# A change to a kernel

A Trainium2 kernel in Tile. Each change is traced through the code before it is run; then its result is given, and at the end why.

## The inputs

From the reference program:

~~~python
D_MODEL = 2048
BATCH = 1
SEQ = 256
DEPTH = 1
CHUNK = 64
Q_BLOCK = 128
ATT_HEADS = 4
ATT_HEAD_DIM = 128
ATT_V_DIM = 2 * ATT_HEAD_DIM
ATT_WIDTH = ATT_HEADS * ATT_V_DIM
ROPE_THETA = 10000.0
CONV_CH = D_MODEL - ATT_WIDTH
CONV_WIDTH = 31
QK_COLS = ATT_HEADS * 2 * ATT_HEAD_DIM
IN_COLS = 2 * QK_COLS + ATT_WIDTH + 2 * CONV_CH
MIX_WIDTH = ATT_WIDTH + CONV_CH
FFN_HIDDEN = int(math.ceil(8 * D_MODEL / 3 / 256) * 256)
EPS = 1e-6
LN_EPS = 1e-5
kernel_name = "hybrid_diffattn_conformerconv_block"
_drawn_inputs = setup_inputs
def setup_inputs(seed: int = 0) -> dict:
    key = jax.random.key(seed)
    ks = jax.random.split(key, 20)
    f32 = jnp.float32
    L = DEPTH
    d = ATT_HEAD_DIM
    nrm = lambda k, shape, s: jax.random.normal(k, shape, f32) * s
    return {
        "x": jax.random.normal(ks[0], (BATCH, SEQ, D_MODEL), f32),
        "norm1_g": 1.0 + nrm(ks[1], (L, D_MODEL), 0.02),
        "w_in": nrm(ks[2], (L, D_MODEL, IN_COLS), D_MODEL ** -0.5),
        "q_norm_g": 1.0 + nrm(ks[3], (L, d), 0.02),
        "k_norm_g": 1.0 + nrm(ks[4], (L, d), 0.02),
        "lambda_q1": nrm(ks[5], (L, d), 0.1),
        "lambda_k1": nrm(ks[6], (L, d), 0.1),
        "lambda_q2": nrm(ks[7], (L, d), 0.1),
        "lambda_k2": nrm(ks[8], (L, d), 0.1),
        "subln_g": 1.0 + nrm(ks[9], (L, ATT_V_DIM), 0.02),
        "conv_w": nrm(ks[10], (L, CONV_WIDTH, 1, CONV_CH), CONV_WIDTH ** -0.5),
        "conv_b": nrm(ks[11], (L, CONV_CH), 0.02),
        "conv_ln_g": 1.0 + nrm(ks[12], (L, CONV_CH), 0.02),
        "conv_ln_b": nrm(ks[13], (L, CONV_CH), 0.02),
        "w_out": nrm(ks[14], (L, MIX_WIDTH, D_MODEL), MIX_WIDTH ** -0.5),
        "norm2_g": 1.0 + nrm(ks[15], (L, D_MODEL), 0.02),
        "w_gate": nrm(ks[16], (L, D_MODEL, FFN_HIDDEN), D_MODEL ** -0.5),
        "w_up": nrm(ks[17], (L, D_MODEL, FFN_HIDDEN), D_MODEL ** -0.5),
        "w_down": nrm(ks[18], (L, FFN_HIDDEN, D_MODEL), FFN_HIDDEN ** -0.5),
    }
def setup_inputs(seed=0):
    import zlib
    import numpy as np
    out = dict(_drawn_inputs(seed))
    spreads = {}
    factors = {'norm1_g': 2.857,
     'q_norm_g': 5.88,
     'k_norm_g': 5.66,
     'lambda_k2': 3.823,
     'subln_g': 5.333,
     'conv_b': 3.369,
     'conv_ln_g': 6.362,
     'conv_ln_b': 7.004,
     'norm2_g': 4.373}
    for name, (base, spread) in spreads.items():
        noise = np.random.default_rng([zlib.crc32(name.encode()), seed]).standard_normal(out[name].shape)
        drawn = base * np.exp(spread * noise) if base else spread * noise
        out[name] = __import__('jax').numpy.asarray(drawn.astype(out[name].dtype))
    for name, factor in factors.items():
        out[name] = (out[name] * factor).astype(out[name].dtype)
    return out
~~~

## The kernel

This version passes the check below.

~~~python
import math
from collections import deque
from contextlib import ExitStack
import numpy as np
import concourse.bass as bass
import concourse.tile as tile
from concourse import mybir
from concourse.masks import make_identity
from concourse._compat import with_exitstack
F32 = mybir.dt.float32
F32R = mybir.dt.float32r
AF = mybir.ActivationFunctionType
ALU = mybir.AluOpType
AX = mybir.AxisListType
P = 128
D = 2048
S = 256
NM = S // P
CHUNK = 64
H = 4
DH = 128
E = 2 * DH
CC = 1024
NCT = CC // P
W = 31
FF = 5632
KD = D // P
N = 512
EPS = 1e-6
LN_EPS = 1e-5
LAMBDA_INIT = 0.8 - 0.6 * math.exp(0.0)
THETA = 10000.0
MASKED = -3.0e38
ROWS = (("norm1_g", "g1", KD), ("norm2_g", "g2", KD), ("subln_g", "sg", 2),
        ("conv_b", "cb", NCT), ("conv_ln_g", "lg", NCT), ("conv_ln_b", "lb", NCT))
VECS = ("q_norm_g", "k_norm_g", "lambda_q1", "lambda_k1", "lambda_q2", "lambda_k2")
NR = sum(n for _, _, n in ROWS)
AT = {key: sum(n for _, _, n in ROWS[:i]) for i, (_, key, _) in enumerate(ROWS)}
NK = 2
WARM = (14, 5)
XPARTS = (range(0, 2), range(2, 4), range(4, 8), range(8, 12), range(12, 16))
CONV_BLOCKS = (1, 1, 2, 2, 2)
DEBUG = 1
AHEAD = 3
RAW_BUFS = 5
AUX = 4
HL_BUFS = 4
KTILE_US = 1.29
TAP_US = 0.396
CHAIN_US = 0.127
LO_US = 0.568
FGROUPS = (6, 5)
def rope_constants():
    inv = np.float32(THETA) ** (-np.arange(0, DH, 2, dtype=np.float32) / np.float32(DH))
    ang = np.arange(S, dtype=np.float32)[:, None] * inv[None, :].astype(np.float32)
    c, s = np.cos(ang), np.sin(ang)
    return np.ascontiguousarray(
        np.stack([np.concatenate([c, c], -1), np.concatenate([-s, s], -1)], 1).astype(np.float32)
    )
@with_exitstack
def tile_block(
    ctx: ExitStack,
    tc: tile.TileContext,
    x, w_in, conv_w, w_out, w_gate, w_up, w_down, gains, vecs, rope, out,
):
    nc = tc.nc
    PSUM = bass.MemoryType.PSUM
    act, dve, pool, pe, sp = nc.scalar, nc.vector, nc.gpsimd, nc.tensor, nc.sync
    const = ctx.enter_context(tc.tile_pool(name="const", bufs=1))
    lhs = ctx.enter_context(tc.tile_pool(name="lhs", bufs=KD))
    wp = ctx.enter_context(tc.tile_pool(name="wp", bufs=4))
    small = ctx.enter_context(tc.tile_pool(name="small", bufs=4))
    prestack = ExitStack()
    pre = prestack.enter_context(tc.tile_pool(name="pre", bufs=2))
    acc_ps = ctx.enter_context(tc.tile_pool(name="acc", bufs=4, space=PSUM))
    aux_ps = ctx.enter_context(tc.tile_pool(name="aux", bufs=AUX, space=PSUM))
    h = [const.tile([P, D], F32, tag=f"h{m}", name=f"h{m}") for m in range(NM)]
    ident = const.tile([P, P], F32, tag="ident", name="ident")
    make_identity(nc, ident)
    neghalf = const.tile([P, 8], F32, tag="neghalf", name="neghalf")
    pool.memset(neghalf, -0.5)
    def warm_up(n):
        warm = aux_ps.tile([P, N], F32, tag="aux", name="ps_warm")
        for _ in range(n):
            pe.transpose(warm[:, :P], ident, ident)
    warm_up(WARM[0])
    rows = const.tile([NR, P], F32, tag="rows", name="rows")
    act.dma_start(out=rows, in_=gains)
    act.copy(small.tile([P, 8], F32, tag="rsq", name="first"), neghalf)
    cols = const.tile([P, NR], F32, tag="cols", name="cols")
    def gain_columns():
        ps = aux_ps.tile([P, N], F32, tag="aux", name="ps_cols")
        pe.transpose(ps[:, :NR], rows, ident[:NR, :NR])
        act.copy(cols, ps[:, :NR])
    def col(key, k):
        return cols[:, AT[key] + k : AT[key] + k + 1]
    cw = const.tile([P, NCT, W], F32, tag="cw", name="cw")
    gcs = {}
    neg_lam = const.tile([P, 1], F32, tag="neg_lam", name="neg_lam")
    cw_rows = [pre.tile([W, N], F32, tag="va", name="cw_rows") for _ in range(CC // N)]
    rt = pre.tile([P, NM, 2, DH], F32, tag="vb", name="rt")
    gb = pre.tile([P, 2, DH], F32, tag="p1", name="gb")
    lamv = pre.tile([P, 4, DH], F32, tag="vc", name="lamv")
    def late_loads():
      for i in range(CC // N):
        sp.dma_start(out=cw_rows[i], in_=conv_w.rearrange("o w i c -> (o w i) c")[:, i * N : (i + 1) * N])
      for t, v in ((gb, vecs[:2]), (lamv, vecs[2:])):
        sp.dma_start(out=t, in_=v.rearrange("(o v) d -> o v d", o=1).to_broadcast(list(t.shape)))
      sp.dma_start(out=rt, in_=rope.rearrange("(m p) c d -> p m c d", p=P))
    def late_constants():
        late_loads()
        yield from lag(4)
        pw = aux_ps.tile([P, N], F32, tag="aux", name="ps_cw")
        for ct in range(NCT):
            pe.transpose(pw[:, ct * W : (ct + 1) * W], cw_rows[ct * P // N][:, ct * P % N : ct * P % N + P], ident[:W, :W])
        act.copy(cw.rearrange("p c w -> p (c w)"), pw[:, : NCT * W])
        while not normed:
            yield
        yield from lag(16)
        pool.tensor_scalar(cols[:, AT["sg"] : AT["sg"] + 2], cols[:, AT["sg"] : AT["sg"] + 2],
                           1.0 - LAMBDA_INIT, 0.0, ALU.mult, ALU.add)
        pool.tensor_scalar(gb[:, 0, :], gb[:, 0, :], 1.0 / math.sqrt(DH), 0.0, ALU.mult, ALU.add)
        hd = DH // 2
        for i, key in enumerate("qk"):
            for m in range(NM):
                t = const.tile([P, 2, DH], F32, tag=f"gcs{key}{m}", name=f"gcs{key}{m}")
                pool.tensor_tensor(t[:, 0, :], rt[:, m, 0, :], gb[:, i, :], ALU.mult)
                pool.tensor_tensor(t[:, 1, :hd], rt[:, m, 1, :hd], gb[:, i, hd:], ALU.mult)
                pool.tensor_tensor(t[:, 1, hd:], rt[:, m, 1, hd:], gb[:, i, :hd], ALU.mult)
                gcs[key, m] = t
        lp = pre.tile([P, 2, DH], F32, tag="att", name="lp")
        for i in range(2):
            pool.tensor_tensor(lp[:, i, :], lamv[:, 2 * i, :], lamv[:, 2 * i + 1, :], ALU.mult)
        yield from lag(4)
        dve.tensor_reduce(ls, lp, AX.X, ALU.add)
    ls = const.tile([P, 2], F32, tag="ls", name="ls")
    def negative_lambda():
        le = const.tile([P, 2], F32, tag="le", name="le")
        act.activation(le, ls, AF.Exp)
        pool.tensor_tensor(neg_lam, le[:, 1:2], le[:, 0:1], ALU.subtract)
        pool.tensor_scalar(neg_lam, neg_lam, 1.0, -LAMBDA_INIT, ALU.mult, ALU.add)
    def rsqrt_mean(dst, ss, n, eps):
        k = dst.shape[-1]
        t = small.tile([P, 8], F32, tag="rsq", name="rsq")
        pool.tensor_scalar(t[:, :k], ss, 1.0 / n, eps, ALU.mult, ALU.add)
        pool.tensor_tensor(dst, t[:, :k], neghalf[:, :k], ALU.pow)
    def lhs_pair(pfx, k):
        hi = lhs.tile([P, S], F32R, tag="lhi", name=f"{pfx}hi{k}")
        lo = lhs.tile([P, S], F32R, tag="llo", name=f"{pfx}lo{k}")
        return hi, lo
    def split_scaled(pair, src, scale):
        hi, lo = pair
        act.activation(hi, src, AF.Copy, scale=scale)
        dve.scalar_tensor_tensor(lo, src, scale, hi.bitcast(F32), ALU.mult, ALU.subtract)
    running = []
    def start(gen):
        running.append(gen)
    def resume():
        for g in list(running):
            if next(g, StopIteration) is StopIteration:
                running.remove(g)
    def lag(n):
        for _ in range(n):
            yield
    held = [0]
    def room(n, hold=0):
        while held[0] + n > AUX:
            yield
        held[0] += hold
    side = []
    credit = [0.0]
    turn = [0]
    def spend(us):
        credit[0] -= us
    def run_side():
        credit[0] = min(credit[0] + KTILE_US, KTILE_US)
        while side and credit[0] > 0:
            side_step()
    def side_step():
        two = side[:2]
        turn[0] += 1
        q = two[turn[0] % len(two)]
        spend(TAP_US if len(two) > 1 else TAP_US + CHAIN_US)
        q.popleft()()
        if not q:
            side.remove(q)
    chunks = []
    before = {}
    def block(w, cols, ks, xs, done=None, bkey=None, first=True, last=True, spare=False, cuts=()):
        ks = list(ks)
        cols = [(cols, N)] if isinstance(cols, int) else cols
        width = sum(n for _, n in cols)
        bkey = bkey if bkey is not None else ("b", len(chunks))
        i = 0
        cuts = list(cuts)
        while i < len(ks):
            part = ks[i : i + (cuts.pop(0) if cuts else NK * N // width)]
            i += len(part)
            chunks.append(dict(w=w, k0=part[0], nk=len(part), cols=cols, width=width, xs=xs, bkey=bkey,
                               first=part[0] == ks[0] and first, last=last and i == len(ks),
                               done=done if i == len(ks) else None, spare=spare))
    def split_chunk(w, k0, nk, cols, width, **_):
        view = lambda t: t.rearrange("p (k n) -> p k n", n=width)[:, :nk]
        raw = view(wp.tile([P, NK * N], F32, tag="raw", name="raw", bufs=RAW_BUFS))
        o = 0
        for c, n in cols:
            sp.dma_start(out=raw[:, :, o : o + n],
                         in_=w[k0 * P : (k0 + nk) * P, c : c + n].rearrange("(k p) n -> p k n", p=P))
            o += n
        hi = view(wp.tile([P, NK * N], F32R, tag="whi", name="whi", bufs=HL_BUFS))
        lo = view(wp.tile([P, NK * N], F32R, tag="wlo", name="wlo", bufs=HL_BUFS))
        act.copy(hi, raw)
        dve.tensor_tensor(lo, raw, hi.bitcast(F32), ALU.subtract)
        spend(LO_US * nk * width / N)
        return hi, lo
    def operand(xs, k):
        while (pair := xs(k)) is None:
            if DEBUG: print("late", k, len(side))
            while side:
                side_step()
            resume()
        return pair
    now=[0]
    def ev(*a):
        print('EV',now[0],*a,'held',held[0],'side',sum(len(q) for q in side))
    accs = {}
    def multiply(c, hi, lo):
        key = c["bkey"]
        if c["first"]:
            if c["spare"]:
                while held[0] + NM > AUX:
                    resume()
                held[0] += NM
                accs[key] = [aux_ps.tile([P, N], F32, tag="aux", name="acc") for _ in range(NM)]
            else:
                accs[key] = [acc_ps.tile([P, N], F32, tag="acc", name="acc") for _ in range(NM)]
        width = c["width"]
        ps = [t[:, :width] for t in accs[key]]
        nk = c["nk"]
        for j in range(nk):
            xhi, xlo = operand(c["xs"], c["k0"] + j)
            for m in range(NM):
                ms = slice(m * P, (m + 1) * P)
                pe.matmul(ps[m], xhi[:, ms], hi[:, j, :], start=c["first"] and j == 0, stop=False)
                pe.matmul(ps[m], xlo[:, ms], hi[:, j, :], start=False, stop=False)
        resume()
        run_side()
        for m in range(NM):
            ms = slice(m * P, (m + 1) * P)
            for j in range(nk):
                xhi, _ = operand(c["xs"], c["k0"] + j)
                pe.matmul(ps[m], xhi[:, ms], lo[:, j, :], start=False, stop=c["last"] and j == nk - 1)
        resume()
        run_side()
        if c["done"]:
            start(c["done"](ps))
    def run_chunks():
        ready = deque()
        n = len(chunks)
        i = 0
        for t in range(n):
            while i < min(n, t + 1 + lead(t)):
                if i in before:
                    before[i]()
                ready.append(split_chunk(**chunks[i]))
                i += 1
            now[0]=t
            multiply(chunks[t], *ready.popleft())
        while running:
            resume()
    xT = {}
    rstd1 = [const.tile([P, 1], F32, tag=f"rstd1_{m}", name=f"rstd1_{m}") for m in range(NM)]
    ss1 = [small.tile([P, D // N], F32, tag=f"ss1_{m}", name=f"ss1_{m}", bufs=1) for m in range(NM)]
    def square_sum(src, accum, **kw):
        junk = pre.tile([P, N], F32, tag="junk", name="junk", bufs=1)
        act.activation(junk[:, : src.shape[-1]], src, AF.Square, accum_out=accum, **kw)
    def x_load(ks):
        cs = slice(ks[0] * P, (ks[-1] + 1) * P)
        for m in range(NM):
            sp.dma_start(out=h[m][:, cs], in_=x[m * P : (m + 1) * P, cs])
    def x_part(ks):
        for k in ks:
            ps = aux_ps.tile([P, N], F32, tag="aux", name="ps_x")
            for m in range(NM):
                pe.transpose(ps[:, m * P : (m + 1) * P], h[m][:, k * P : (k + 1) * P], ident)
            xT[k] = lhs_pair("x", k)
            split_scaled(xT[k], ps[:, :S], col("g1", k))
    def x_rest():
        c = 0
        for part in XPARTS[1:]:
            x_part(part)
            yield
            yield
            if part[-1] % (N // P) == N // P - 1:
                for m in range(NM):
                    square_sum(h[m][:, c * N : (c + 1) * N], ss1[m][:, c : c + 1])
                c += 1
        for m in range(NM):
            ss = small.tile([P, 1], F32, tag="ss1", name="ss1")
            dve.tensor_reduce(ss, ss1[m], AX.X, ALU.add)
            rsqrt_mean(rstd1[m], ss, D, EPS)
        yield
        normed.append(True)
    normed = []
    NB = N // P
    HN = N // 2
    upad = [pre.tile([P, NB, S + W - 1], F32, tag=f"upad{b}", name=f"upad{b}", bufs=1) for b in range(CC // N)]
    for b in range(CC // N):
        pool.memset(upad[b][:, :, : W - 1], 0.0)
    y = pre.tile([P, NCT, S], F32, tag="y", name="y", bufs=1)
    def glu_done(c0, nc_, ps):
        ev('glu_done',c0)
        w = nc_ * P
        while not normed:
            yield
        yield
        sig = []
        for m in range(NM):
            sig.append(pre.tile([P, HN], F32, tag="p1", name="sig"))
            act.activation(sig[m][:, :w], ps[m][:, :w], AF.Sigmoid, scale=rstd1[m])
        yield from lag(2)
        us = []
        for m in range(NM):
            u = pre.tile([P, HN], F32, tag="wt", name="u", bufs=4)
            dve.scalar_tensor_tensor(u[:, :w], ps[m][:, w:], rstd1[m], sig[m][:, :w], ALU.mult, ALU.mult)
            us.append(u)
        spend(0.25)
        yield from lag(3)
        yield from room(1)
        pt = aux_ps.tile([P, 2, S], F32, tag="aux", name="ps_u")
        for j in range(nc_):
            for m in range(NM):
                pe.transpose(pt[:, j, m * P : (m + 1) * P], us[m][:, j * P : (j + 1) * P], ident)
        act.copy(upad[c0 // NB][:, c0 % NB : c0 % NB + nc_, W - 1 :], pt[:, :nc_])
        yield
        cts = range(c0, c0 + nc_)
        for ct in cts:
            act.activation(y[:, ct, :], upad[ct // NB][:, ct % NB, :S], AF.Identity,
                           bias=col("cb", ct), scale=cw[:, ct, :1])
            side.append(deque((lambda k=k, ct=ct: tap(k, ct)) for k in range(1, W)))
    def tap(k, ct):
        src = upad[ct // NB][:, ct % NB, k : k + S]
        wk = cw[:, ct, k : k + 1]
        dve.scalar_tensor_tensor(y[:, ct, :], src, wk, y[:, ct, :], ALU.mult, ALU.add)
        if k == W - 1:
            tapped[ct // NB] += 1
            if tapped[ct // NB] == NB:
                start(conv_back(ct // NB))
    tapped = [0, 0]
    ytok = {}
    stats = [small.tile([P, 2, dve.BN_STATS_DIM], F32, tag=f"stats{m}", name=f"stats{m}", bufs=1) for m in range(NM)]
    mixc = {}
    mixa = {}
    def conv_back(b):
        ev('conv_back',b)
        pts = []
        yield from room(2, 2)
        for m in range(NM):
            pt = aux_ps.tile([P, N], F32, tag="aux", name="ps_y")
            for i in range(NB):
                pe.transpose(pt[:, i * P : (i + 1) * P], y[:, b * NB + i, m * P : (m + 1) * P], ident)
            pts.append(pt)
        yield
        for m in range(NM):
            dve.bn_stats(stats[m][:, b, :], pts[m])
            yt = upad[b].rearrange("p c s -> p (c s)")[:, m * N : (m + 1) * N]
            act.copy(yt, pts[m])
            ytok[m, b] = yt
        held[0] -= 2
        spend(0.3)
        if b == 0:
            return
        yield
        lnr, lnb = [], []
        for m in range(NM):
            mv = small.tile([P, 2], F32, tag="mv", name="mv")
            dve.bn_aggr(mv, stats[m].rearrange("p a b -> p (a b)"))
            r = small.tile([P, 1], F32, tag="lnr", name="lnr")
            rsqrt_mean(r, mv[:, 1:2], 1.0, LN_EPS)
            nmr = small.tile([P, 1], F32, tag="lnb", name="lnb")
            pool.tensor_tensor(nmr, mv[:, 0:1], r, ALU.mult)
            pool.tensor_scalar(nmr, nmr, -1.0, 0.0, ALU.mult, ALU.add)
            lnr.append(r)
            lnb.append(nmr)
        yield
        yield
        for b in range(2):
            for m in range(NM):
                act.activation(ytok[m, b], ytok[m, b], AF.Identity, bias=lnb[m], scale=lnr[m])
            yield
        for b in range(2):
            for t in range(NB // 2):
                yield from room(1)
                pt = aux_ps.tile([P, 2, S], F32, tag="aux", name="ps_ln")
                for j in range(2):
                    i = 2 * t + j
                    for m in range(NM):
                        pe.transpose(pt[:, j, m * P : (m + 1) * P], ytok[m, b][:, i * P : (i + 1) * P], ident)
                for j in range(2):
                    ct = b * NB + 2 * t + j
                    z = pre.tile([P, S], F32, tag="z", name="z")
                    act.activation(z, pt[:, j, :], AF.Silu, bias=col("lb", ct), scale=col("lg", ct))
                    hi = pre.tile([P, S], F32R, tag="mchi", name=f"mchi{ct}", bufs=NCT)
                    lo = pre.tile([P, S], F32R, tag="mclo", name=f"mclo{ct}", bufs=NCT)
                    act.copy(hi, z)
                    dve.tensor_tensor(lo, z, hi.bitcast(F32), ALU.subtract)
                    mixc[ct] = (hi, lo)
                    ev('mixc',ct)
                spend(0.7)
                yield
    v_sb = [pre.tile([P, H * E], F32, tag=f"v{m}", name=f"v{m}", bufs=1) for m in range(NM)]
    qkT = {key: pre.tile([P, 2 * H, S], F32, tag=f"{key}T", name=f"{key}T", bufs=1) for key in "qk"}
    def qk_done(key, b, ps):
        ev('qk_done',key,b)
        for m in range(NM):
            yield
            start(qk_rows(key, b, m, ps[m]))
            yield
        if key == "q":
            while not all((k, b, m) in placed for k in "qk" for m in range(NM)):
                yield
            if b == 0:
                negative_lambda()
            for hd in (2 * b, 2 * b + 1):
                start(attend_scores(hd))
                yield from lag(4)
    placed = set()
    def qk_rows(key, b, m, ps):
        G = N // DH
        ss = small.tile([P, G], F32, tag="ssq", name="ssq")
        for j in range(G):
            square_sum(ps[:, j * DH : (j + 1) * DH], ss[:, j : j + 1], scale=rstd1[m])
        f = small.tile([P, G], F32, tag="fq", name="fq")
        rsqrt_mean(f, ss, DH, EPS)
        pool.tensor_scalar(f, f, rstd1[m], 0.0, ALU.mult, ALU.add)
        yield from lag(2)
        qn = pre.tile([P, G, DH], F32, tag="va", name="qn")
        for j in range(G):
            act.activation(qn[:, j, :], ps[:, j * DH : (j + 1) * DH], AF.Copy, scale=f[:, j : j + 1])
        yield from lag(2)
        t1 = pre.tile([P, G, DH], F32, tag="vb", name="t1")
        t2 = pre.tile([P, G, DH], F32, tag="vc", name="t2")
        tab = gcs[key, m]
        hd = DH // 2
        bc = lambda ap, n: ap.unsqueeze(1).to_broadcast([P, G, n])
        dve.tensor_tensor(t1, qn, bc(tab[:, 0, :], DH), ALU.mult)
        dve.tensor_tensor(t2[:, :, :hd], qn[:, :, hd:], bc(tab[:, 1, :hd], hd), ALU.mult)
        dve.tensor_tensor(t2[:, :, hd:], qn[:, :, :hd], bc(tab[:, 1, hd:], hd), ALU.mult)
        dve.tensor_tensor(t1, t1, t2, ALU.add)
        spend(1.65)
        yield from lag(4)
        yield from room(1)
        pt = aux_ps.tile([P, G, P], F32, tag="aux", name="ps_qk")
        for j in range(G):
            pe.transpose(pt[:, j, :], t1[:, j, :], ident)
        act.copy(qkT[key][:, b * G : (b + 1) * G, m * P : (m + 1) * P], pt)
        placed.add((key, b, m))
    wTs = {}
    def attend_scores(hd):
        scs = []
        yield
        yield from room(2, 2)
        for m in range(NM):
            L = (m + 1) * P
            sc = aux_ps.tile([P, 2, S], F32, tag="aux", name="ps_s")
            for c in range(2):
                g = 2 * hd + c
                pe.matmul(sc[:, c, :L], qkT["q"][:, g, m * P : (m + 1) * P], qkT["k"][:, g, :L],
                          start=True, stop=True)
            scs.append(sc)
        yield from lag(2)
        nmxs, prs, sms = [], [], []
        for m in range(NM):
            L = (m + 1) * P
            sc = scs[m]
            dve.memset(sc[:CHUNK, :, L - CHUNK : L], MASKED)
            nmx = small.tile([P, 2], F32, tag="nmx", name="nmx")
            dve.tensor_reduce(nmx, sc[:, :, :L], AX.X, ALU.max, negate=True)
            nmxs.append(nmx)
        spend(0.1)
        yield from lag(3)
        for m in range(NM):
            L = (m + 1) * P
            pr = pre.tile([P, 2, S], F32, tag="pr", name="pr", bufs=4)
            sm = small.tile([P, 2], F32, tag="sm", name="sm")
            for c in range(2):
                act.activation(pr[:, c, :L], scs[m][:, c, :L], AF.Exp, bias=nmxs[m][:, c : c + 1],
                               accum_out=sm[:, c : c + 1])
            prs.append(pr)
            sms.append(sm)
        held[0] -= 2
        yield from lag(2)
        rs, a1s = [], []
        for m in range(NM):
            r = small.tile([P, 2], F32, tag="r", name="r")
            dve.reciprocal(r, sms[m])
            a1 = small.tile([P, 1], F32, tag="a1", name="a1")
            pool.tensor_tensor(a1, r[:, 1:2], neg_lam, ALU.mult)
            rs.append(r)
            a1s.append(a1)
        spend(0.3)
        yield from lag(2)
        p1s = []
        for m in range(NM):
            L = (m + 1) * P
            p1 = pre.tile([P, S], F32, tag="p1", name="p1")
            act.activation(p1[:, :L], prs[m][:, 1, :L], AF.Copy, scale=a1s[m])
            p1s.append(p1)
        yield from lag(2)
        wts = []
        for m in range(NM):
            L = (m + 1) * P
            wt = pre.tile([P, S], F32, tag="wt", name="wt", bufs=4)
            dve.scalar_tensor_tensor(wt[:, :L], prs[m][:, 0, :L], rs[m][:, 0:1], p1s[m][:, :L], ALU.mult, ALU.add)
            wts.append(wt)
        spend(0.4)
        yield from lag(4)
        yield from room(1)
        pt = aux_ps.tile([P, 3, P], F32, tag="aux", name="ps_wt")
        pe.transpose(pt[:, 0, :], wts[0][:, :P], ident)
        pe.transpose(pt[:, 1, :], wts[1][:, :P], ident)
        pe.transpose(pt[:, 2, :], wts[1][:, P:], ident)
        wT = qkT["q"][:, 2 * hd : 2 * hd + 2, :].rearrange("p g s -> p (g s)")[:, : 3 * P].rearrange("p (k s) -> p k s", k=3)
        act.copy(wT, pt)
        wTs[hd] = wT
        ev('wT',hd)
    def v_done(b, ps):
        ev('v_done',b)
        yield
        for m in range(NM):
            act.activation(v_sb[m][:, b * N : (b + 1) * N], ps[m], AF.Copy, scale=rstd1[m])
        yield
        for hd in (2 * b, 2 * b + 1):
            start(attend_values(hd))
            yield
    def attend_values(hd):
        while hd not in wTs:
            yield
        wT = wTs.pop(hd)
        ev('av start',hd)
        rs, atts = [], []
        yield from room(1, 1)
        o = aux_ps.tile([P, NM, E], F32, tag="aux", name="ps_o")
        for m in range(NM):
            for k in range(m + 1):
                pe.matmul(o[:, m, :], wT[:, (0 if m == 0 else 1 + k), :], v_sb[k][:, hd * E : (hd + 1) * E],
                          start=k == 0, stop=k == m)
        yield
        for m in range(NM):
            ss = small.tile([P, 1], F32, tag="sso", name="sso")
            square_sum(o[:, m, :], ss)
            r = small.tile([P, 1], F32, tag="ro", name="ro")
            rsqrt_mean(r, ss, E, EPS)
            rs.append(r)
        yield
        yield
        for m in range(NM):
            at_ = pre.tile([P, E], F32, tag="att", name="att")
            act.activation(at_, o[:, m, :], AF.Copy, scale=rs[m])
            atts.append(at_)
        held[0] -= 1
        yield
        yield from room(1)
        pt = aux_ps.tile([P, 2, S], F32, tag="aux", name="ps_at")
        for e in range(2):
            for m in range(NM):
                pe.transpose(pt[:, e, m * P : (m + 1) * P], atts[m][:, e * P : (e + 1) * P], ident)
        for e in range(2):
            mixa[2 * hd + e] = lhs_pair("a", 2 * hd + e) if hd >= 2 else tuple(
                pre.tile([P, S], F32R, tag=t, name=t, bufs=4) for t in ("mahi", "malo"))
            split_scaled(mixa[2 * hd + e], pt[:, e, :], col("sg", e))
            ev('mixa',2*hd+e)
        spend(-0.9)
    hT = {}
    ss2 = [const.tile([P, 4], F32, tag=f"ss2_{m}", name=f"ss2_{m}") for m in range(NM)]
    rstd2 = [const.tile([P, 1], F32, tag=f"rstd2_{m}", name=f"rstd2_{m}") for m in range(NM)]
    def out_done(n, ps):
        ev('out_done',n)
        cs = slice(n * N, (n + 1) * N)
        for m in range(NM):
            dve.tensor_tensor(h[m][:, cs], h[m][:, cs], ps[m], ALU.add)
        if n == 2:
            held[0] -= NM
        yield
        for t in range(N // P):
            k = n * (N // P) + t
            yield from room(1)
            pt = aux_ps.tile([P, N], F32, tag="aux", name="ps_h")
            for m in range(NM):
                pe.transpose(pt[:, m * P : (m + 1) * P], h[m][:, k * P : (k + 1) * P], ident)
            hT[k] = lhs_pair("h", k)
            split_scaled(hT[k], pt[:, :S], col("g2", k))
            if t % 2:
                yield
        for m in range(NM):
            square_sum(h[m][:, cs], ss2[m][:, n : n + 1])
        if n == D // N - 1:
            yield
            for m in range(NM):
                ss = small.tile([P, 1], F32, tag="ssh", name="ssh")
                dve.tensor_reduce(ss, ss2[m], AX.X, ALU.add)
                rsqrt_mean(rstd2[m], ss, D, EPS)
            yield
            yield
            prestack.close()
            ffn["pool"] = ctx.enter_context(tc.tile_pool(name="ffn", bufs=1))
    ffn = {}
    actT = {}
    sil = {}
    def silu_done(ps):
        yield
        for m in range(NM):
            sil[m] = ffn["pool"].tile([P, N], F32, tag="sil", name="sil", bufs=4)
            act.activation(sil[m], ps[m], AF.Silu, scale=rstd2[m])
    def up_done(j, ps):
        fp = ffn["pool"]
        yield
        aa = []
        for m in range(NM):
            a = fp.tile([P, N], F32, tag="a", name="a", bufs=4)
            dve.scalar_tensor_tensor(a, ps[m], rstd2[m], sil[m], ALU.mult, ALU.mult)
            aa.append(a)
        yield
        for t in range(N // P // 2):
            pt = aux_ps.tile([P, 2, S], F32, tag="aux", name="ps_a")
            for i in range(2):
                for m in range(NM):
                    c = (2 * t + i) * P
                    pe.transpose(pt[:, i, m * P : (m + 1) * P], aa[m][:, c : c + P], ident)
            hi = fp.tile([P, 2, S], F32R, tag="ahi", name="ahi", bufs=FGROUPS[0] * 2)
            lo = fp.tile([P, 2, S], F32R, tag="alo", name="alo", bufs=FGROUPS[0] * 2)
            act.copy(hi, pt)
            dve.tensor_tensor(lo, pt, hi.bitcast(F32), ALU.subtract)
            for i in range(2):
                actT[j * (N // P) + 2 * t + i] = (hi[:, i, :], lo[:, i, :])
            yield
    def down_done(g, n, ps):
        cs = slice(n * N, (n + 1) * N)
        for m in range(NM):
            dve.tensor_tensor(h[m][:, cs], h[m][:, cs], ps[m], ALU.add)
            if g == len(FGROUPS) - 1:
                sp.dma_start(out=out[m * P : (m + 1) * P, cs], in_=h[m][:, cs])
        yield
    QC, KC, VC, AC, GC = 0, 1024, 2048, 3072, 4096
    fx, fh, fa = xT.get, hT.get, actT.get
    fm = lambda k: mixa.get(k) if k < 8 else mixc.get(k - 8)
    c0 = 0
    for nc_ in CONV_BLOCKS:
        block(w_in, [(GC + c0 * P, nc_ * P), (AC + c0 * P, nc_ * P)], range(KD), fx,
              lambda ps, c0=c0, nc_=nc_: glu_done(c0, nc_, ps), cuts=[len(p) for p in XPARTS] if c0 == 0 else ())
        c0 += nc_
    for b in range(2):
        block(w_in, KC + b * N, range(KD), fx, lambda ps, b=b: qk_done("k", b, ps))
        block(w_in, QC + b * N, range(KD), fx, lambda ps, b=b: qk_done("q", b, ps))
    for b in range(2):
        block(w_in, VC + b * N, range(KD), fx, lambda ps, b=b: v_done(b, ps))
    for ks, first, last in ((range(0, 4), True, False), (range(4, 8), False, False), (range(8, 16), False, True)):
        for n in range(3):
            block(w_out, n * N, ks, fm, (lambda ps, n=n: out_done(n, ps)) if last else None,
                  bkey=("o", n), first=first, last=last, spare=n == 2)
    block(w_out, 3 * N, range(16), fm, lambda ps: out_done(3, ps))
    j0 = 0
    for g, nb in enumerate(FGROUPS):
        for j in range(j0, j0 + nb):
            block(w_gate, j * N, range(KD), fh, silu_done)
            block(w_up, j * N, range(KD), fh, lambda ps, j=j: up_done(j, ps))
        for n in range(D // N):
            block(w_down, n * N, range(j0 * 4, (j0 + nb) * 4), fa, lambda ps, g=g, n=n: down_done(g, n, ps))
        j0 += nb
    lead = lambda t: 1 if t < len(XPARTS) else AHEAD
    for c, part in enumerate(XPARTS):
        before[c] = lambda part=part: x_load(part)
    before[0] = lambda: (x_load(XPARTS[0]), gain_columns(), x_part(XPARTS[0]), warm_up(WARM[1]), start(x_rest()))
    before[len(XPARTS)] = lambda: start(late_constants())
    run_chunks()
_FLAT = {"x": (S, D), "w_in": (D, 5120), "conv_w": (1, W, 1, CC), "w_out": (D, D), "w_gate": (D, FF),
         "w_up": (D, FF), "w_down": (FF, D)}
def kernel(**inputs):
    import concourse.bacc as _bacc
    from concourse.bass_utils import run_bass_kernel_spmd as _run
    nc = _bacc.Bacc("TRN2", target_bir_lowering=False, num_devices=1)
    arrays, args = {}, []
    given = {name: np.asarray(inputs[name]).reshape(shape) for name, shape in _FLAT.items()}
    given["gains"] = np.concatenate([np.asarray(inputs[name]).reshape(n, P) for name, _, n in ROWS])
    given["vecs"] = np.concatenate([np.asarray(inputs[name]).reshape(1, DH) for name in VECS])
    given["rope"] = rope_constants()
    for name, a in given.items():
        a = np.ascontiguousarray(a)
        arrays[f"in_{name}_dram"] = a
        args.append(nc.dram_tensor(f"in_{name}_dram", a.shape, mybir.dt.from_np(a.dtype), kind="ExternalInput").ap())
    args.append(nc.dram_tensor("out_0_dram", (S, D), F32, kind="ExternalOutput").ap())
    with tile.TileContext(nc) as tc, tc.manual_schedule():
        tile_block(tc, *args)
    r = _run(nc, [arrays], core_ids=[0])
    return np.asarray(r.results[0]["out_0_dram"]).reshape(1, S, D)
~~~

## The check

Each version is built for the chip and then run in the instruction-level simulator with its race detector on. The run must end, and the outputs must be finite and agree with the reference within bounds. A version can fail by a data race, a semaphore race, a deadlock, NaN or inf, wrong values, a read of memory that it has not written, or a refusal by the build. The simulator fills memory that was never written with NaN and refuses most reads of bytes that still belong to an earlier tile. Tile gives a tile its slot at its first write; tiles of one tag take their slots in the order in which the code first writes them, while other ready work may be reordered; a deadlock over slots is found when the kernel is built. The race detector takes semaphore waits and drains, with what follows from them, as order. Queue order serves between TensorE's matmuls and transposes, except in the row-tile case below; on another engine it does not order a compute instruction's write after an earlier compute instruction's read, whatever the distance. It also counts as data races, when nothing orders them, two engines on one PSUM bank and 32-partition quadrant, reads included; two matmuls from different row tiles of one tiling mode into one bank and quadrant; and two Pool instructions in which different Q7 cores both read or both write the same 16 partitions, the cores being counted from each operand's start partition. A wait on an engine's compute instruction covers its earlier compute instructions. Most reads of SBUF or PSUM bytes last written under another tensor's name are refused, padding included.

## Change 1, to the kernel above

~~~diff
--- before.py
+++ after.py
@@ -117,9 +117,8 @@
         while not normed:
             yield
         yield from lag(16)
-        pool.tensor_scalar(cols[:, AT["sg"] : AT["sg"] + 2], cols[:, AT["sg"] : AT["sg"] + 2],
-                           1.0 - LAMBDA_INIT, 0.0, ALU.mult, ALU.add)
-        pool.tensor_scalar(gb[:, 0, :], gb[:, 0, :], 1.0 / math.sqrt(DH), 0.0, ALU.mult, ALU.add)
+        act.mul(cols[:, AT["sg"] : AT["sg"] + 2], cols[:, AT["sg"] : AT["sg"] + 2], 1.0 - LAMBDA_INIT)
+        act.mul(gb[:, 0, :], gb[:, 0, :], 1.0 / math.sqrt(DH))
         hd = DH // 2
         for i, key in enumerate("qk"):
             for m in range(NM):
@@ -128,7 +127,7 @@
                 pool.tensor_tensor(t[:, 1, :hd], rt[:, m, 1, :hd], gb[:, i, hd:], ALU.mult)
                 pool.tensor_tensor(t[:, 1, hd:], rt[:, m, 1, hd:], gb[:, i, :hd], ALU.mult)
                 gcs[key, m] = t
-        lp = pre.tile([P, 2, DH], F32, tag="att", name="lp")
+        lp = pre.tile([P, 2, DH], F32, tag="att", name="lp", bufs=4)
         for i in range(2):
             pool.tensor_tensor(lp[:, i, :], lamv[:, 2 * i, :], lamv[:, 2 * i + 1, :], ALU.mult)
         yield from lag(4)
@@ -398,7 +397,7 @@
                         pe.transpose(pt[:, j, m * P : (m + 1) * P], ytok[m, b][:, i * P : (i + 1) * P], ident)
                 for j in range(2):
                     ct = b * NB + 2 * t + j
-                    z = pre.tile([P, S], F32, tag="z", name="z")
+                    z = pre.tile([P, S], F32, tag="p1", name="z")
                     act.activation(z, pt[:, j, :], AF.Silu, bias=col("lb", ct), scale=col("lg", ct))
                     hi = pre.tile([P, S], F32R, tag="mchi", name=f"mchi{ct}", bufs=NCT)
                     lo = pre.tile([P, S], F32R, tag="mclo", name=f"mclo{ct}", bufs=NCT)
@@ -555,7 +554,7 @@
         yield
         yield
         for m in range(NM):
-            at_ = pre.tile([P, E], F32, tag="att", name="att")
+            at_ = pre.tile([P, E], F32, tag="att", name="att", bufs=4)
             act.activation(at_, o[:, m, :], AF.Copy, scale=rs[m])
             atts.append(at_)
         held[0] -= 1
~~~

### Trace

1. Hunks in order.
   - The scalings of `cols[:, sg]` and `gb[:, 0, :]` move from Pool to ScalarE (`act.mul`).
   - `lp`, tag `att`, gets bufs=4.
   - `z` moves from tag `z` to tag `p1`, which has two slots shared with `gb`, `sig` and `p1`.
   - `at_` gets bufs=4.

2. Sizes. `lp` and `at_` are 1024 B each, so `att` grows from 2 to 4 slots, +2048 B. Tag `z` disappears, 2 x 1024 B, so -2048 B. `gb`, `sig`, `p1` and `z` are all 1024 B. The `pre` total is unchanged, so space is settled.

3. Operands. `act.mul` takes SBUF fp32 in place with a constant. The Trainium skill's page on ScalarE allows multiplication by a constant there. `cols` is written by `act.copy(cols, ps[:, :NR])`, and `gb` by the `sp.dma_start` in `late_loads`. Both writes precede the muls, and the values are the same as before.

4. Does `z` in `p1` collide with live attention `p1` tiles? An attention pair lives across `lag(2)`. Chunks run: 5+4+8+8+8=33 for conv, then K0,Q0,K1,Q1 to t=64, V to t=80. Heads 2 and 3 start about t=71 and 73, and read their `p1` about 12 resumes later, by about t=80. `z` needs all 240 taps. Per chunk, credit is 2.58 us less 1.136 us for lo, about 3.6 taps, so 66 chunks plus roughly 18 us of other spends. That puts `conv_back(1)` near t=85 or later. Each `z` is read by the copy and the subtract emitted right after it. An overlap is unlikely on this estimate.

5. `att` with four slots: `lp` is first in the tag and is read by `dve.tensor_reduce(ls, lp, AX.X, ALU.add)`. The `at_` pairs come much later. More slots only loosen the waits.

6. Tag `p1` early on: who holds its two slots while `gb` waits for its scaling? Count resumes, two per chunk. `x_rest` runs parts at #1, #3, #5, #7, the last sums at #9, and `normed` at #10 (t=4). `late_constants` starts before multiply 4, so `late_loads` issues at #9 and gives `gb` a slot. `lag(4)` ends at #13, where `normed` is already true, and `lag(16)` ends at #29 (t=14). The muls and all `gb` readers are therefore emitted at #29.

7. `glu_done` of block 0 starts after t=4. #11 takes the plain `yield`, and #12 (t=5) emits `sig[0]` and `sig[1]`. With `gb` in one slot and `sig[0]` in the other, `sig[1]` is the third tile of a two-slot tag. It needs the release of `sig[0]` or of `gb`.

8. Can `sig[0]` release it? Its reader is `dve.scalar_tensor_tensor(u...)` at #14, in t=6. Between #12 and #14 stands the split of chunk 9: `act.copy(hi, raw)`, then `dve.tensor_tensor(lo, raw, hi...)`. In queue order that copy is behind `sig[1]` on ScalarE, and `u` is behind `lo` on VectorE. So `sig[1]` -> `u` -> `lo` -> `hi` -> `sig[1]` closes when the written engine order is kept. `sig[0]` gives no escape.

9. Can `gb` release it? Before the change every `gb` accessor after the DMA was on Pool: `pool.tensor_scalar(gb...)` and the `pool.tensor_tensor` products. Pool has nothing queued between the rstd work and these that needs later ScalarE output, `rt` comes by DMA, and the `gcs` tiles are single const tiles. Pool could run far ahead, free `gb` and admit `sig[1]`.

10. Afterwards `act.mul(gb[:, 0, :], ...)` is emitted at #29 on ScalarE, behind `sig[1]` from #12. The Pool products need its result, `gb` is released only after them, and `sig[1]` waits for that release. The `cols` mul ahead of it sits in the same queue. The Trainium skill's page on TensorE calls the ScalarE queue strict FIFO, so nothing overtakes at run time. Both releases now lie behind `sig[1]`.

11. Could the build move ready work ahead of `sig[1]`? The kernel is built under `tc.manual_schedule()`, whose body is not printed. The lags place each instruction by hand, which points to written order per engine. If ready ScalarE work may pass, the mul or the copy goes first and the cycle opens. That is the remaining doubt.

12. Weighing. Values, space and the `z` move show no fault. The slot cycle on `p1` at t=5 comes first: `sig[1]` waits for `gb`, whose release now needs a later ScalarE instruction. The forecast is a deadlock over slots, found at build, conditional on the written order being kept.

Verdict before the run: it deadlocks (chance of passing: 32 in 100).

### Result

The version deadlocked.

~~~text
DeadlockException: Deadlock detected!
Tile sig_485 (needed by I-486, InstActivation from kernel.py::319) is waiting for a slot of tag 'p1' of pool 'pre' (bufs=2); all of that tag's slots are held by gb_112, sig_483.
Tile raw_655 (needed by I-656, InstDMACopy from kernel.py::206) is waiting for a slot of tag 'raw' (without tag= or offset=, a tile's tag is its name) of pool 'wp' (bufs=5); all of that tag's slots are held by raw_487, raw_532, raw_563, raw_602, raw_630.
If the tiles on a line above must be live at the same time, raise bufs= for their tag or give some of them another tag.
  line 691, in kernel: with tile.TileContext(nc) as tc, tc.manual_schedule():
~~~

## Trying a fix

Step 10 found it: `sig_485` is `sig[1]`, and `gb_112` and `sig_483` fill `p1` (bufs=2); `raw_655`, whose five `raw` slots are held, likely follows. A repair can take `gb` out of `p1`; the widened `att` has spare slots of its size.

~~~diff
--- before.py
+++ after.py
@@ -100,5 +100,5 @@
     cw_rows = [pre.tile([W, N], F32, tag="va", name="cw_rows") for _ in range(CC // N)]
     rt = pre.tile([P, NM, 2, DH], F32, tag="vb", name="rt")
-    gb = pre.tile([P, 2, DH], F32, tag="p1", name="gb")
+    gb = pre.tile([P, 2, DH], F32, tag="att", name="gb", bufs=4)
     lamv = pre.tile([P, 4, DH], F32, tag="vc", name="lamv")
     def late_loads():
~~~

With `gb` in `att`, the first `sig` pair takes both `p1` slots and no longer waits for the ScalarE scaling. `gb` and `lp` use two of four `att` slots and are released long before the later `at_` tiles; the space total stays the same. The remaining risk is `z` in `p1`: if `conv_back(1)` came between an attention `p1` pair and its `wt`, another cycle could form, but the estimate puts it several chunks later. Chance of passing: 86 in 100.

The patched version passed the check.

The run confirms that the slot cycle is gone and that the `z` move, the four `att` slots and both `act.mul` lines pass together; no run tested a hunk alone, and the patched version was not run on a chip. The patch cures the fault for the check. It keeps all of the change; `gb` now uses one of the four `att` slots, so a later `at_` tile may wait for its release. Taking `gb` out of `p1` was not the only way to break this cycle: a third `p1` slot, as the message suggests, would also admit `sig[1]`, at 1024 B more per partition.

## Why change 1 failed

The deciding rule is that a tile waiting for a slot also holds back what its engine's queue places behind it, so at least one slot of its tag must come free without that later work. It follows from `tc.manual_schedule()` keeping the written order per engine, which the deadlock bears out. Before the change, `gb` was scaled and consumed on Pool, which could finish ahead of the waiting ScalarE instruction.

On a chip. The build stops while the instructions are being ordered, so no program exists and nothing reaches a chip.

The trace in hindsight. The forecast was right, and step 10 decided it: both releases lie behind `sig[1]`; steps 6 to 8 supplied the timing and closed the other slot. Recounting gives the same resumes #9, #12, #14 and #29, and chunk 9 as the split between. Step 11 left open whether ready ScalarE work might pass; the deadlock settles that it did not here. Step 4 rested on an estimate of tap progress; the patched version keeps `z` in `p1` and passes, which settles that doubt for the check. The `raw` line of the message follows from the same cycle: `raw_487`, numbered just after `sig_485`, is the tile of chunk 9, whose copy stands behind `sig[1]`, so it and the later `raw` tiles are not released.

To carry over. When an operation moves to another engine under a hand-ordered schedule, list the tiles whose release it controls, and check whether an earlier instruction on the new engine's queue waits, directly or through another engine, for one of those slots, with no other slot of the tag that can come free first.
